# Rescheduling of the modulation dot products across the two layers, and a two-rate pace for the expert-row gathers in the PEER first phase

A Trainium2 kernel in Tile, reviewed for correctness before it was run.

## The reference

~~~python
import math
import jax, jax.numpy as jnp
from jax import lax
import numpy as np
D_MODEL = 1024
BATCH = 1
SEQ = 128
DEPTH = 2
DEC_BATCH = 1
DEC_SEQ = 512
PAST_LEN = 128
GRID_W = 64
BLOCK = 128
GROUP_W = D_MODEL // 4
A_HEADS = 4
A_HD = GROUP_W // A_HEADS
B_HEADS = 4
B_KV = 2
B_HD = GROUP_W // B_HEADS
B_GROUP = B_HEADS // B_KV
WINDOW = 128
C_HEADS = 4
C_HD = GROUP_W // C_HEADS
C_SUB = C_HD // 2
D_GROUPS = 4
D_GW = GROUP_W // D_GROUPS
POOL_SIZES = (2, 4, 8, 16)
PROJ_WIDTHS = (GROUP_W, GROUP_W,
               B_HEADS * B_HD, B_KV * B_HD, B_KV * B_HD,
               GROUP_W, GROUP_W, GROUP_W,
               GROUP_W)
P_COLS = sum(PROJ_WIDTHS)
PROJ_SPLITS = [int(s) for s in np.cumsum(PROJ_WIDTHS)[:-1]]
PK_HEADS = 8
N_KEYS = 128
N_EXPERTS = N_KEYS * N_KEYS
D_KEY = 128
PK_TOPK = 16
ROPE_BASE = 10000.0
ALPHA = (2 * DEPTH) ** 0.25
BETA = (8 * DEPTH) ** -0.25
LN_EPS = 1e-5
kernel_name = 'hybrid_flow_prefix_step'
def layer_norm(x):
    xf = x.astype(jnp.float32)
    mu = jnp.mean(xf, axis=-1, keepdims=True)
    var = jnp.mean(jnp.square(xf - mu), axis=-1, keepdims=True)
    return ((xf - mu) * lax.rsqrt(var + LN_EPS)).astype(x.dtype)
def rms_norm(x, g):
    xf = x.astype(jnp.float32)
    return (xf * lax.rsqrt(jnp.mean(xf * xf, axis=-1, keepdims=True) + LN_EPS)).astype(x.dtype) * g
def axial_rope(n_tok, dim):
    rows = n_tok // GRID_W
    row = jnp.repeat(jnp.arange(rows, dtype=jnp.float32), GRID_W)
    col = jnp.tile(jnp.arange(GRID_W, dtype=jnp.float32), rows)
    nf = dim // 4
    inv = ROPE_BASE ** (-jnp.arange(nf, dtype=jnp.float32) / nf)
    ar = row[:, None] * inv
    ac = col[:, None] * inv
    ang = jnp.concatenate([ar, ar, ac, ac], axis=-1)
    return jnp.cos(ang), jnp.sin(ang)
def apply_rope(x, rope):
    cos, sin = rope
    shp = (cos.shape[0],) + (1,) * (x.ndim - 3) + (cos.shape[1],)
    cos = cos.reshape(shp)
    sin = sin.reshape(shp)
    x1, x2, x3, x4 = jnp.split(x, 4, axis=-1)
    rot = jnp.concatenate([-x2, x1, -x4, x3], axis=-1)
    return (x * cos + rot * sin).astype(x.dtype)
def sweep_query_blocks(fn, q):
    b, t = q.shape[:2]
    qb = jnp.moveaxis(q.reshape((b, t // BLOCK, BLOCK) + q.shape[2:]), 1, 0)
    out = jnp.moveaxis(lax.map(fn, qb), 0, 1)
    return out.reshape((b, t) + out.shape[3:])
def softmax_with_sink(logits, sink):
    full = jnp.concatenate([logits, jnp.broadcast_to(sink, logits.shape[:-1] + (1,))], axis=-1)
    return jax.nn.softmax(full, axis=-1)[..., :-1]
def chunk_gating(u, v, w_s, b_s):
    b, s, h, d = v.shape
    vc = v.reshape(b, s // BLOCK, BLOCK, h, d)
    mixed = jnp.einsum('hpq,bnqhd->bnphd', w_s, vc) + b_s.T[None, None, :, :, None]
    return u * mixed.reshape(b, s, h, d)
def window_attn_context(q, k, v, sink):
    scale = B_HD ** -0.5
    sink = sink.astype(jnp.float32).reshape(B_KV, B_GROUP, 1, 1)
    def blk(qb):
        qg = qb.reshape(qb.shape[0], BLOCK, B_KV, B_GROUP, B_HD)
        s = jnp.einsum('bqkgd,bskd->bkgqs', qg, k).astype(jnp.float32) * scale
        p = softmax_with_sink(s, sink).astype(v.dtype)
        return jnp.einsum('bkgqs,bskd->bqkgd', p, v).reshape(qb.shape)
    return sweep_query_blocks(blk, q)
def window_attn_latent(q, k, v, k_ctx, v_ctx, sink):
    b, t = q.shape[:2]
    nb = t // BLOCK
    scale = B_HD ** -0.5
    qb = q.reshape(b, nb, BLOCK, B_KV, B_GROUP, B_HD)
    def band(x):
        xb = x.reshape(b, nb, BLOCK, B_KV, B_HD)
        xp = jnp.pad(xb, ((0, 0), (1, 1), (0, 0), (0, 0), (0, 0)))
        return jnp.concatenate([xp[:, :-2], xp[:, 1:-1], xp[:, 2:]], axis=2)
    kb, vb = band(k), band(v)
    qpos = jnp.arange(nb)[:, None] * BLOCK + jnp.arange(BLOCK)[None, :]
    kpos = (jnp.arange(nb)[:, None] - 1) * BLOCK + jnp.arange(3 * BLOCK)[None, :]
    rel = kpos[:, None, :] - qpos[:, :, None]
    valid = (jnp.abs(rel) <= WINDOW) & (kpos[:, None, :] >= 0) & (kpos[:, None, :] < t)
    s_loc = jnp.einsum('bnqkgd,bnskd->bnkgqs', qb, kb).astype(jnp.float32) * scale
    s_loc = jnp.where(valid[None, :, None, None], s_loc, -jnp.inf)
    s_ctx = jnp.einsum('bnqkgd,bskd->bnkgqs', qb, k_ctx).astype(jnp.float32) * scale
    p = softmax_with_sink(jnp.concatenate([s_loc, s_ctx], axis=-1),
                          sink.astype(jnp.float32).reshape(B_KV, B_GROUP, 1, 1)).astype(v.dtype)
    o = (jnp.einsum('bnkgqs,bnskd->bnqkgd', p[..., :3 * BLOCK], vb)
         + jnp.einsum('bnkgqs,bskd->bnqkgd', p[..., 3 * BLOCK:], v_ctx))
    return o.reshape(b, t, B_HEADS, B_HD)
def diff_attn(q, k, v, lam):
    scale = C_SUB ** -0.5
    def blk(qb):
        s = jnp.einsum('bqhjd,bshjd->bhjqs', qb, k).astype(jnp.float32) * scale
        p = jax.nn.softmax(s, axis=-1)
        w = p[:, :, 0] - lam * p[:, :, 1]
        return jnp.einsum('bhqs,bshd->bqhd', w.astype(v.dtype), v)
    return sweep_query_blocks(blk, q)
def multiscale_pool(z, w_pool, pool_scale):
    b, s, _ = z.shape
    zf = z.astype(jnp.float32)
    cs = jnp.concatenate([jnp.zeros((b, 1, GROUP_W), jnp.float32), jnp.cumsum(zf, axis=1)], axis=1)
    t = jnp.arange(s)
    outs = []
    for g, w in enumerate(POOL_SIZES):
        lo = jnp.clip(t - w // 2, 0, s)
        hi = jnp.clip(t + w // 2, 0, s)
        c0, c1 = g * D_GW, (g + 1) * D_GW
        mean = (cs[:, hi, c0:c1] - cs[:, lo, c0:c1]) / (hi - lo).astype(jnp.float32)[None, :, None]
        outs.append(mean - zf[:, :, c0:c1])
    pooled = jnp.stack(outs, axis=2)
    y = jnp.einsum('bsgc,gcd->bsgd', pooled, w_pool).reshape(b, s, GROUP_W)
    return (y * pool_scale).astype(z.dtype)
def peer(x, w_q, sub_keys, u_tab, v_tab):
    b, s, d = x.shape
    xt = x.reshape(-1, d)
    nt = xt.shape[0]
    q = (xt @ w_q).reshape(nt, PK_HEADS, 2, D_KEY // 2)
    sc = jnp.einsum('thjd,jnd->thjn', q, sub_keys).astype(jnp.float32)
    sv, si = lax.top_k(sc, PK_TOPK)
    cand = sv[:, :, 0, :, None] + sv[:, :, 1, None, :]
    cv, ci = lax.top_k(cand.reshape(nt, PK_HEADS, PK_TOPK * PK_TOPK), PK_TOPK)
    i1 = jnp.take_along_axis(si[:, :, 0], ci // PK_TOPK, axis=-1)
    i2 = jnp.take_along_axis(si[:, :, 1], ci % PK_TOPK, axis=-1)
    idx = i1 * N_KEYS + i2
    gate = jax.nn.softmax(cv, axis=-1)
    def blk(args):
        xb, ib, gb = args
        ue = jnp.take(u_tab, ib, axis=0)
        act = jax.nn.gelu(jnp.einsum('thkd,td->thk', ue, xb).astype(jnp.float32))
        ve = jnp.take(v_tab, ib, axis=0)
        return jnp.einsum('thk,thkd->td', (gb * act).astype(xb.dtype), ve)
    nblk = nt // BLOCK
    out = lax.map(blk, (xt.reshape(nblk, BLOCK, d),
                        idx.reshape(nblk, BLOCK, PK_HEADS, PK_TOPK),
                        gate.reshape(nblk, BLOCK, PK_HEADS, PK_TOPK)))
    return out.reshape(b, s, d)
def trunk_layer(x, mod, w_in, w_out, chunk_w, chunk_b, sink, lam, subln_g, lam_init,
                pool_w, pool_scale, ln_g, ln_b, peer_wq, peer_keys, peer_u, peer_v, latent=None):
    b, s, _ = x.shape
    sh1, sc1, g1, sh2, sc2, g2 = jnp.split(mod, 6, axis=-1)
    h = layer_norm(x) * (1 + sc1) + sh1
    a_u, a_v, bq, bk, bv, cq, ck, cv, dz = jnp.split(h @ w_in, PROJ_SPLITS, axis=-1)
    u = jax.nn.gelu(a_u).reshape(b, s, A_HEADS, A_HD)
    v = jax.nn.gelu(a_v).reshape(b, s, A_HEADS, A_HD)
    o_a = chunk_gating(u, v, chunk_w, chunk_b).reshape(b, s, GROUP_W)
    bq = bq.reshape(b, s, B_HEADS, B_HD)
    bk = bk.reshape(b, s, B_KV, B_HD)
    bv = bv.reshape(b, s, B_KV, B_HD)
    cq = cq.reshape(b, s, C_HEADS, 2, C_SUB)
    ck = ck.reshape(b, s, C_HEADS, 2, C_SUB)
    cv = cv.reshape(b, s, C_HEADS, C_HD)
    if latent is None:
        o_b = window_attn_context(bq, bk, bv, sink)
        o_c = diff_attn(cq, ck, cv, lam)
    else:
        rope_b, rope_c, kb_ctx, vb_ctx, kc_ctx, vc_ctx = latent
        o_b = window_attn_latent(apply_rope(bq, rope_b), apply_rope(bk, rope_b), bv, kb_ctx, vb_ctx, sink)
        o_c = diff_attn(apply_rope(cq, rope_c),
                        jnp.concatenate([kc_ctx, apply_rope(ck, rope_c)], axis=1),
                        jnp.concatenate([vc_ctx, cv], axis=1), lam)
    o_c = rms_norm(o_c, subln_g) * (1.0 - lam_init)
    o_d = multiscale_pool(dz, pool_w, pool_scale)
    o = jnp.concatenate([o_a, o_b.reshape(b, s, GROUP_W), o_c.reshape(b, s, GROUP_W), o_d], axis=-1) @ w_out
    x = layer_norm(ALPHA * x + g1 * o) * ln_g[0] + ln_b[0]
    h = layer_norm(x) * (1 + sc2) + sh2
    f = peer(h, peer_wq, peer_keys, peer_u, peer_v)
    x = layer_norm(ALPHA * x + g2 * f) * ln_g[1] + ln_b[1]
    return x, (bk, bv, ck, cv)
def setup_inputs(seed: int = 0) -> dict:
    key = jax.random.key(seed)
    ks = jax.random.split(key, 26)
    def nrm(k, shape, s):
        return jax.random.normal(k, shape, jnp.float32) * s
    return {
        'x_prompt': nrm(ks[0], (BATCH, SEQ, D_MODEL), 1.0),
        'x_sample': nrm(ks[1], (DEC_BATCH, DEC_SEQ, D_MODEL), 1.0),
        'c': nrm(ks[2], (DEC_BATCH, D_MODEL), 1.0),
        'cache_win_k': nrm(ks[3], (DEC_BATCH, DEPTH, PAST_LEN, B_KV, B_HD), 1.0),
        'cache_win_v': nrm(ks[4], (DEC_BATCH, DEPTH, PAST_LEN, B_KV, B_HD), 1.0),
        'cache_diff_k': nrm(ks[5], (DEC_BATCH, DEPTH, PAST_LEN, C_HEADS, 2, C_SUB), 1.0),
        'cache_diff_v': nrm(ks[6], (DEC_BATCH, DEPTH, PAST_LEN, C_HEADS, C_HD), 1.0),
        'c_ctx': nrm(ks[7], (D_MODEL,), 1.0),
        'w_mod': nrm(ks[8], (DEPTH, D_MODEL, 6 * D_MODEL), 0.5 * D_MODEL ** -0.5),
        'b_mod': nrm(ks[9], (DEPTH, 6 * D_MODEL), 0.01),
        'w_in': nrm(ks[10], (DEPTH, D_MODEL, P_COLS), D_MODEL ** -0.5),
        'w_out': nrm(ks[11], (DEPTH, D_MODEL, D_MODEL), BETA * D_MODEL ** -0.5),
        'chunk_w': nrm(ks[12], (DEPTH, A_HEADS, BLOCK, BLOCK), BLOCK ** -0.5),
        'chunk_b': 1.0 + nrm(ks[13], (DEPTH, A_HEADS, BLOCK), 0.01),
        'win_sink': nrm(ks[14], (DEPTH, B_HEADS), 0.5),
        'diff_lam_q': nrm(ks[15], (DEPTH, 2, C_SUB), 0.1),
        'diff_lam_k': nrm(ks[16], (DEPTH, 2, C_SUB), 0.1),
        'diff_subln_g': 1.0 + nrm(ks[17], (DEPTH, C_HD), 0.02),
        'pool_w': nrm(ks[18], (DEPTH, D_GROUPS, D_GW, D_GW), D_GW ** -0.5),
        'pool_scale': 1.0 + nrm(ks[19], (DEPTH, GROUP_W), 0.02),
        'ln_g': 1.0 + nrm(ks[20], (DEPTH, 2, D_MODEL), 0.02),
        'ln_b': nrm(ks[21], (DEPTH, 2, D_MODEL), 0.01),
        'peer_wq': nrm(ks[22], (DEPTH, D_MODEL, PK_HEADS * D_KEY), D_MODEL ** -0.5),
        'peer_keys': nrm(ks[23], (DEPTH, 2, N_KEYS, D_KEY // 2), (D_KEY // 2) ** -0.5),
        'peer_u': nrm(ks[24], (DEPTH, N_EXPERTS, D_MODEL), D_MODEL ** -0.5),
        'peer_v': nrm(ks[25], (DEPTH, N_EXPERTS, D_MODEL), BETA),
    }
def reference(x_prompt, x_sample, c, cache_win_k, cache_win_v, cache_diff_k, cache_diff_v, c_ctx,
              w_mod, b_mod, w_in, w_out, chunk_w, chunk_b, win_sink, diff_lam_q, diff_lam_k,
              diff_subln_g, pool_w, pool_scale, ln_g, ln_b, peer_wq, peer_keys, peer_u, peer_v):
    n_lat = x_sample.shape[1]
    rope_b = axial_rope(n_lat, B_HD)
    rope_c = axial_rope(n_lat, C_SUB)
    y_p, y_s = x_prompt, x_sample
    kbs, vbs, kcs, vcs = [], [], [], []
    for l in range(DEPTH):
        lam_init = 0.8 - 0.6 * math.exp(-0.3 * l)
        lam = (jnp.exp(jnp.sum(diff_lam_q[l, 0] * diff_lam_k[l, 0]).astype(jnp.float32))
               - jnp.exp(jnp.sum(diff_lam_q[l, 1] * diff_lam_k[l, 1]).astype(jnp.float32)) + lam_init)
        shared = (w_in[l], w_out[l], chunk_w[l], chunk_b[l], win_sink[l], lam, diff_subln_g[l], lam_init,
                  pool_w[l], pool_scale[l], ln_g[l], ln_b[l], peer_wq[l], peer_keys[l], peer_u[l], peer_v[l])
        mod_ctx = (jax.nn.silu(c_ctx) @ w_mod[l] + b_mod[l])[None, None, :]
        y_p, (kb, vb, kc, vc) = trunk_layer(y_p, mod_ctx, *shared)
        kbs.append(kb)
        vbs.append(vb)
        kcs.append(kc)
        vcs.append(vc)
        mod_lat = (jax.nn.silu(c) @ w_mod[l] + b_mod[l])[:, None, :]
        y_s, _ = trunk_layer(y_s, mod_lat, *shared,
                             latent=(rope_b, rope_c, cache_win_k[:, l], cache_win_v[:, l],
                                     cache_diff_k[:, l], cache_diff_v[:, l]))
    new_win_k = jnp.stack(kbs, axis=1)
    new_win_v = jnp.stack(vbs, axis=1)
    new_diff_k = jnp.stack(kcs, axis=1)
    new_diff_v = jnp.stack(vcs, axis=1)
    return (y_p, y_sample_out := y_s, new_win_k, new_win_v, new_diff_k, new_diff_v)
_first_inputs = setup_inputs
def setup_inputs(seed=0):
    import zlib
    import numpy as np
    out = dict(_first_inputs(seed))
    spreads = {}
    factors = {'cache_win_k': 8.0,
     'cache_win_v': 7.448,
     'cache_diff_k': 5.036,
     'cache_diff_v': 4.709,
     'b_mod': 4.021,
     'chunk_b': 8.0,
     'win_sink': 8.0,
     'diff_lam_q': 8.0,
     'diff_lam_k': 8.0,
     'diff_subln_g': 8.0,
     'pool_scale': 8.0}
    for name, (base, spread) in spreads.items():
        noise = np.random.default_rng([zlib.crc32(name.encode()), seed]).standard_normal(out[name].shape)
        drawn = base * np.exp(spread * noise) if base else spread * noise
        out[name] = __import__('jax').numpy.asarray(drawn.astype(out[name].dtype))
    for name, factor in factors.items():
        out[name] = (out[name] * factor).astype(out[name].dtype)
    return out
_narrow_inputs = setup_inputs
def setup_inputs(seed=0):
    out = dict(_narrow_inputs(seed))
    wider = {'chunk_b': 7.98, 'win_sink': 7.01, 'diff_subln_g': 5.01, 'pool_scale': 4.49}
    for name, times in wider.items():
        mean = out[name].mean()
        out[name] = (mean + times * (out[name] - mean)).astype(out[name].dtype)
    return out
_drawn_inputs = setup_inputs
def setup_inputs(seed=0):
    import zlib
    import numpy as np
    out = dict(_drawn_inputs(seed))
    spreads = {}
    factors = {}
    for name, (base, spread) in spreads.items():
        noise = np.random.default_rng([zlib.crc32(name.encode()), seed]).standard_normal(out[name].shape)
        drawn = base * np.exp(spread * noise) if base else spread * noise
        out[name] = __import__('jax').numpy.asarray(drawn.astype(out[name].dtype))
    for name, factor in factors.items():
        out[name] = (out[name] * factor).astype(out[name].dtype)
    return out
~~~

## The kernel before

This version passed the check below.

Parts that the change does not touch are left out, as marked.

~~~python
import contextlib
import math
import numpy as np
import concourse.bass as bass
from concourse import mybir
F32 = mybir.dt.float32
F32R = mybir.dt.float32r
F16 = mybir.dt.float16
BF16 = mybir.dt.bfloat16
I32 = mybir.dt.int32
U32 = mybir.dt.uint32
AF = mybir.ActivationFunctionType
OP = mybir.AluOpType
AX = mybir.AxisListType
PSUM = bass.MemoryType.PSUM
DRAM = bass.MemoryType.DRAM
D = 1024
DEPTH = 2
NT = 5
NL = 4
PT = 4
TOK = NT * 128
GRID_W = 64
POOL_SIZES = (2, 4, 8, 16)
ALPHA = (2 * DEPTH) ** 0.25
EPS = 1e-5
NEG = -1e30
LOWEST = -3.0e38
GSCALE = 32768.0
QK_B = 384
HPERM = (0, 2, 1, 3)
GLD = 4
TAIL = 3
PTL = 0
WG = 2
XV = ()
PLAN = 'VVPVVVPVVPVVVVVV'
WMB = 12
KLAG = 2
XA = 3
NP = (0, 2)
KV = (4, 5, 6, 7)
NCH = 128
ORDER = (4, 0, 1, 2, 3)
LAG = 1
ASPLIT = 112
# ... lines 47 to 49 left out
DELAY = 12
LEAD = 48
MODN = 9
MID = 32
IDLE = 1
NS = 0
MD = (4, 5, 6, 7)
LOV = 0
POOLB = 4
XB = 7
XS = 2
WENG = 1
EB = 6
GV = 4
GAHEAD = 3
APOOL = 12
ETB = 2
VT = 2
RC = (0.7, 1, 1)
RB = (0, 1, 1)
RP = (0, 0.2, 0.2)
FILL = (3, 2, 2)
XLAST = 120
TILES = (3, 0, 1, 2)
GS = 32
PARTS = 128 // GS
R0 = 128 - GS
DN = 512 - GS
VEND = 118
VSTEPS = 128 + GS + PARTS
CS = 32 ** -0.5
def build(tc, nc, I, O, dbg=None):
    V, S, G, T = nc.vector, nc.scalar, nc.gpsimd, nc.tensor
# ... lines 83 to 87 left out
    per = tc.alloc_tile_pool(name="per", bufs=1)
    strm = tc.alloc_tile_pool(name="strm", bufs=1)
    dram = tc.alloc_tile_pool(name="scratch", bufs=1, space=DRAM)
    ps_pool = tc.alloc_tile_pool(name="ps", bufs=1, space=PSUM)
# ... lines 92 to 94 left out
    def bank(pool, name):
        return pool.tile([128, 512], F32, name=name, bufs=2)
# ... lines 97 to 103 left out
    def p2():
        turn[0] += 1
        pool = extra[0] if PA[0] and turn[0] % 2 else ps_pool
        return pool.tile([128, 1024], F32, name="p2", bufs=1)
    def halves():
        ps = p2()
        return ps[:, :512], ps[:, 512:]
    def phase(name, wide):
# ... lines 112 to 114 left out
        extra[0] = name and tc.alloc_tile_pool(name=name, bufs=1, space=PSUM, reuse_waits="tile")
    def raw_tile():
        return strm.tile([128, D], F32, name="raw", bufs=3)
# ... lines 118 to 120 left out
    def hl_tile():
        return strm.tile([128, D], F32R, name="hl", bufs=10)
    cT = per.tile([128, 8, 2], F32, name="cT")
    load(cT, I["cT"])
    ident = per.tile([128, 128], F32, name="ident")
    nc.scalar.dma_start(ident, I["ident"])
    def x_tile(n, dt=F32):
        return per.tile([128, D], dt, name=f"x{n}", bufs=1)
    xs = [x_tile(n) for n in range(NT)]
    xd = [dram.tile([128, D], F32, name=f"xd{n}") for n in range(NT)]
    xm = [[dram.tile([128, D], F32, name=f"xm{l}_{n}") for n in range(NT)] for l in range(DEPTH)]
    sT = per.tile([128, 8, 2], F32, name="sT")
    S.activation(sT, cT, AF.Silu)
    bmod = per.tile([128, DEPTH, 48], F32, name="bmod")
    load(bmod, I["bmod"])
    iota2 = per.tile([128, 128, 2], F16, name="iota2")
    G.iota(iota2, pattern=[[1, 128], [0, 2]], base=0, channel_multiplier=0, allow_small_or_imprecise_dtypes=True)
    iota16 = per.tile([128, 16], F32, name="iota16")
    G.iota(iota16, pattern=[[1, 16]], base=0, channel_multiplier=0, allow_small_or_imprecise_dtypes=True)
    mhalf = per.tile([128, NT], F32, name="mhalf")
    G.memset(mhalf, -0.5)
    masks = per.tile([128, 2, 128], BF16, name="masks")
    identb = per.tile([128, 128], BF16, name="identb")
    V.tensor_copy(identb, ident)
    Hhi = per.tile([128, 8, TOK], F32R, name="Hhi")
    Hlo = per.tile([128, 8, TOK], F32R, name="Hlo")
    lam = per.tile([128, DEPTH], F32, name="lam")
    nsink = per.tile([128, DEPTH, 4], F32, name="nsink")
    modT = [per.tile([128, 2, 48], F32, name=f"modT{l}") for l in range(DEPTH)]
    xsum = per.tile([128, NT, 2], F32, name="xsum")
    pscale = per.tile([128, DEPTH, 2], F32, name="pscale")
    chb = per.tile([128, DEPTH, 4], F32, name="chb")
    subg = per.tile([128, DEPTH, 64], F32, name="subg")
    def small_constants(sp):
# ... lines 155 to 160 left out
        mf = sp.tile([128, 2, 128], F32, name="mf")
        q(mf, I["masks"])
        V.tensor_copy(masks, mf)
        lq = sp.tile([128, DEPTH * 2, 32], F32, name="lq")
        lk = sp.tile([128, DEPTH * 2, 32], F32, name="lk")
# ... lines 166 to 168 left out
        ls = sp.tile([128, DEPTH, 2], F32, name="ls")
        V.tensor_reduce(ls, lq.rearrange("p (l j) d -> p l j d", j=2), axis=AX.X, op=OP.add)
        le = sp.tile([128, DEPTH, 2], F32, name="le")
# ... lines 172 to 183 left out
    def sum_coefs(src, parts, jk):
        c = per.tile([128, 4], F32, name="cf", bufs=8)
# ... lines 186 to 205 left out
    def modulate_steps(n, l, c_sh, c_sc, xn, pr, hf):
# ... lines 207 to 220 left out
        yield
        split(Hhi[:, :, ts], Hlo[:, :, ts], hf, V if LOV or n == PT and PTL else G)
    def modulate_T(n, *a):
        for _ in modulate_steps(n, *a):
# ... lines 225 to 257 left out
    def mod_rows(P, ps=None):
        out = []
        for g in range(2):
            t = P.tile([128, D], F32, name="rowb", bufs=2)
# ... lines 262 to 273 left out
    def mod_block(P, l, b, sB, bufs):
        w = P.tile([128, D], F32, name="wm", bufs=bufs)
        load(w, I["wmodT"][l, b])
        jk = P.tile([128, D], BF16, name="jk", bufs=1)
        dot_mod(w, l, b, sB, jk)
    def opening(P):
        win = I["win"][0]
        sB = mod_rows(P, lambda: bank(extra[0], "sx"))
        xT = P.tile([128, 8, TOK], F32, name="xT")
# ... lines 283 to 304 left out
        def mod_in(b, how):
            if how == "P":
                apply_mod(0, b, [load_mod(0, b, P.tile([128, D], F32, name="wm", bufs=WMB))], bank(extra[0], "sx"))
            elif how == "V":
                mod_block(P, 0, b, sB, WMB)
            else:
                t = [P.tile([128, D], F32, name="wm", bufs=WMB) for _ in range(2)]
# ... lines 312 to 322 left out
                    V.tensor_scalar(xT[:, k, ts], xT[:, k, ts], sc, sh, op0=OP.mult, op1=OP.add)
            pace[0] = S.activation(Hhi[:, k, :], xT[:, k, :], AF.Copy)
            (V if k in KV else G).tensor_sub(Hlo[:, k, :], xT[:, k, :], Hhi[:, k, :].bitcast(F32))
            wh, wl = (t[:, (k % 2) * 512:(k % 2 + 1) * 512] for t in w[k // 2])
            for n in ORDER:
                ts = slice(n * 128, (n + 1) * 128)
                mm(acc[n], Hhi[:, k, ts], wh, k == 0, False)
                mm(acc[n], Hhi[:, k, ts], wl, False, False)
                mm(acc[n], Hlo[:, k, ts], wh, False, k == 7)
        with tc.manual_schedule(engines={mybir.EngineType.PE}):
            for n in ORDER[:XA]:
                tile_in(n)
            for k in range(8):
                mod_in(8 + k, PLAN[2 * k])
                mod_in(k, PLAN[2 * k + 1])
                if k == 0:
                    for n in ORDER[XA:]:
                        tile_in(n)
                if k % 2 == 0:
                    w[k // 2] = load_pair(win[1], k // 2, G)
                if k >= KLAG:
                    hidden(k - KLAG)
            for k in range(8 - KLAG, 8):
                hidden(k)
        return acc, load_w(win[2], G)
    def first_sum(n):
        S.activation(Hlo[:, :, n * 128:(n + 1) * 128], xs[n].rearrange("p (a b) -> p a b", a=8), AF.Copy,
                     accum_out=xsum[:, n, 1:2])
    def late_mods(l, P, o3):
        sB = []
        for g in range(2):
            t = o3[g].rearrange("p a b -> p (a b)")
            nc.scalar.dma_start(t, bcast_rows(I["crow"][g], D))
            S.activation(t, t, AF.Silu)
            sB.append(t)
        jk = o3[2][:, 0].bitcast(BF16)
        for b in range(16, MID):
            pt = P.tile([128, 2, 2], F32, name="mp", bufs=4)
            for i in range(2):
                c = slice(i * 512, (i + 1) * 512)
                w = P.tile([128, 640], F32, name="e", bufs=EB)[:, :512]
                load(w, I["wmodT"][l, b, :, c])
                for g in range(2):
                    if POOLB and b % POOLB == 0:
                        t = P.tile([128, 640], F32, name="e", bufs=EB)[:, :512] if g == 0 else w
                        G.tensor_mul(t, w, sB[g][:, c])
                        S.activation(t, t, AF.Copy, accum_out=pt[:, g, i:i + 1])
                    else:
                        V.scalar_tensor_tensor(jk, w, 1.0, sB[g][:, c], op0=OP.mult, op1=OP.mult,
                                               accum_out=pt[:, g, i:i + 1])
            V.tensor_add(modT[l][:, :, b:b + 1], pt[:, :, 0:1], pt[:, :, 1:2])
            finish_mod(l, b, b + 1, modT[l][:, :, b:b + 1])
            yield
    def dot_mod(w, l, b, sB, jk):
        for g in range(2):
            V.scalar_tensor_tensor(jk, w, 1.0, sB[g], op0=OP.mult, op1=OP.mult,
                                   accum_out=modT[l][:, g, b:b + 1])
        finish_mod(l, b, b + 1, modT[l][:, :, b:b + 1])
    def mod_steps(P, blocks, bufs):
        sB = mod_rows(P)
        for l, b in blocks:
            mod_block(P, l, b, sB, bufs)
            yield
    def finish_mod(l, b0, b1, v):
        V.tensor_add(modT[l][:, :, b0:b1], v, bmod[:, l, None, b0:b1].to_broadcast([128, 2, b1 - b0]))
        for s in (8, 32):
            lo, hi = max(s, b0), min(s + 8, b1)
            if lo < hi:
                V.tensor_scalar(modT[l][:, :, lo:hi], modT[l][:, :, lo:hi], 1.0, None, op0=OP.add)
    def gate_row(r, l, g, c, ps):
        for k in range(8):
            T.transpose(ps[:, k * 128:(k + 1) * 128],
                        modT[l][:, g, c + k:c + k + 1].to_broadcast([128, 128]), ident)
# ... lines 396 to 400 left out
    def post_norm(pool, n, parts, lg, lb, out):
        c = sum_coefs(xs[n], parts, pool.tile([128, D], BF16, name="jk", bufs=1))
        V.scalar_tensor_tensor(xs[n], xs[n], c[:, 0:1], lg, op0=OP.add, op1=OP.mult)
        V.scalar_tensor_tensor(xs[n], xs[n], c[:, 1:2], lb, op0=OP.mult, op1=OP.add, accum_out=out)
    def row512(P):
        return P.tile([128, 512], F32, name="proj", bufs=3)
    def mixers(l, P, acc, w):
# ... lines 408 to 411 left out
        for k, d in (("C", 32), ("B", 64)):
            tab[k] = P.tile([128, 2, NL, d], F32, name="rope" + k)
            load(tab[k], I["rope" + k])
        rC = [P.tile([128, 5 + s, 256], F32, name=f"rC{s}") for s in range(2)]
        kTB = P.tile([128, 5, 128], F32, name="kTB")
        kTBp = P.tile([128, 128], F32, name="kTBp")
        vBc = P.tile([128, 128], F32, name="vBc")
        vCc = P.tile([128, 4, 64], F32, name="vCc")
# ... lines 420 to 424 left out
        o3 = [P.tile([128, 4, 256], F32, name="o3", bufs=3) for _ in range(3)]
# ... lines 426 to 429 left out
        pw = P.tile([128, 2, 128], F32, name="pw")
# ... lines 431 to 434 left out
        oC = P.tile([128, NT, 4, 64], F32, name="oC")
        xr = [x_tile(n, F32R) for n in range(NT)]
        k3 = P.tile([128, 896], F32R, name="k3")
# ... lines 438 to 449 left out
        def tail_v(n, ps):
            vC[n] = P.tile([128, 4, 64], F32, name="vC", bufs=NT)
            dz[n] = P.tile([128, 256], F32, name="dz", bufs=7)
# ... lines 453 to 456 left out
        def tail_b(n, ps):
            pb = row512(P)
            vB[n] = P.tile([128, 128], F32, name="vB", bufs=NT)
# ... lines 460 to 467 left out
            def late():
# ... lines 469 to 471 left out
                qTB[n] = P.tile([128, 2, 128], F32, name="qTB", bufs=NT)
# ... lines 473 to 481 left out
                    mm(pm[:, h * 64:(h + 1) * 64], cw[:, h, :], pa[:, 256 + h * 64:256 + (h + 1) * 64], h == 0, True)
                for h in range(4):
                    V.scalar_tensor_tensor(oA[n][:, h * 64:(h + 1) * 64], pm[:, h * 64:(h + 1) * 64],
                                           chb[:, l, h:h + 1], pa[:, h * 64:(h + 1) * 64],
                                           op0=OP.add, op1=OP.mult)
            return late
        def dense_steps(w, first):
            late = None
            for g, tail in list(enumerate((tail_c, tail_v, tail_b, tail_a)))[first:]:
                nw = []
                for n in ORDER:
                    pre = n == ORDER[-1] and g < 3
                    if pre:
                        nw.append(load_pair(win[g + 1], 0, WENG and V))
                    ps = pacc()
                    for i, _ in enumerate(mm3_steps(ps, n, w)):
                        if i == DELAY and late:
                            late()
                            late = None
                        if pre and i in (5, 11, 17):
                            nw.append(load_pair(win[g + 1], len(nw), WENG and V))
                        if i == 23:
                            late = tail(n, ps)
                        yield
                w = nw
            yield
            late()
        for n in ORDER if acc else ():
            tail_c(n, acc[n])
        dense = dense_steps(w, 1 if acc else 0)
        mods = late_mods(l, P, o3)
        done = [0]
        def fill(k):
            for _ in range(k):
                next(dense, None)
                done[0] += 1
                if done[0] % MODN == 0:
                    next(mods, None)
        if l:
            fill(NT * 24)
        env = dict(P=P, l=l, oB=oB, oC=oC, qTB=qTB, kTB=kTB, kTBp=kTBp, vB=vB, vBc=vBc, rC=rC,
                   vC=vC, vCc=vCc, qst=qst, kst=kst)
        B, Q, C = [b_stream(env)], [pool_stream(P, l, dz, oD, pw)], [c_stream(env)]
        def weave(streams, k, until):
            acc, d, go = [0.0] * len(streams), 0.0, True
            while go and not until():
                todo = []
                for i, (g, r) in enumerate(streams):
                    acc[i] += r
                    while acc[i] >= 1:
                        todo.append(g)
                        acc[i] -= 1
                go = not todo
                for g in todo:
                    go |= not next(g, 1)
                    d += k / len(todo)
                    while d >= 1:
                        fill(1)
                        d -= 1
        never = lambda: False
        with tc.manual_schedule(engines={mybir.EngineType.PE}):
            fill(LEAD)
            weave([(C[0], RC[0])], FILL[0], lambda: len(vC) == NT)
            weave([(C[0], RC[1]), (B[0], RB[1]), (Q[0], RP[1])], FILL[1], lambda: len(qTB) == NT)
            weave([(C[0], RC[2]), (B[0], RB[2]), (Q[0], RP[2])], FILL[2], never)
            fill(480)
            for _ in Q[0]:
                pass
        for n in ORDER:
            ts = slice(n * 128, (n + 1) * 128)
            split(Hhi[:, 6:8, ts], Hlo[:, 6:8, ts], oD[n])
            oc = oC[:, n].rearrange("p h d -> p (h d)")
            for b0, srcs in ((0, (oA[n],)), (2, (oB[n], oc))):
# ... lines 555 to 560 left out
    def pool_stream(P, l, dz, oD, pw):
        for n in ORDER:
# ... lines 563 to 568 left out
            for i, (m, s) in enumerate(slots):
                t = raw_tile()[:, :512].rearrange("p (a b) -> p a b", a=4)
                load(t, I["pmat"][s])
                for g in range(4):
                    mm(pd[:, g * 64:(g + 1) * 64], t[:, g, :], dz[m][:, g * 64:(g + 1) * 64], i == 0 and g == 0,
                       i == len(slots) - 1)
            pT = P.tile([128, 256], F32, name="sq", bufs=1)
# ... lines 576 to 580 left out
            qT = P.tile([128, 256], F32, name="sq", bufs=1)
# ... lines 582 to 586 left out
            o = P.tile([128, 2, 128], F32, name="dz", bufs=7)
# ... lines 588 to 597 left out
    def c_stack(v, h):
        P = v["P"]
        for j in range(2):
            q, k = v["qst"][h % 2 * 2 + j], v["kst"][h % 2 * 2 + j]
            rs = []
            for s in range(2):
                nb, c = 5 + s, h * 64 + j * 32
                r = P.tile([128, nb * 96], F32R, name=f"th{s}").rearrange("p (a b c) -> p a b c", a=nb, b=3)
# ... lines 606 to 617 left out
    def c_score(v, n, h, st, j):
        P = v["P"]
        q, k = v["qst"][h % 2 * 2 + j], v["kst"][h % 2 * 2 + j]
        t = P.tile([128, 640], F32, name="e", bufs=EB)
        if j == 0:
            st.update(e=[], sm=P.tile([128, 2], F32, name="smc", bufs=4))
        st["e"].append(t)
        mx = P.tile([128, 2], F32, name="mxc", bufs=4)
# ... lines 626 to 638 left out
        if j == 1:
            W = 128 if n == PT else 640
            c = P.tile([128, 4], F32, name="cc", bufs=4)
# ... lines 642 to 647 left out
    def c_turn(v, n, h, st):
        P, nk, e = v["P"], st["nk"], st["e"][0]
        eT = st["eT"] = P.tile([128, 640], F32, name="eT", bufs=ETB)
# ... lines 651 to 659 left out
    def c_values(v, n, h, st):
# ... lines 661 to 667 left out
        if h == 3:
            sq = P.tile([128, 256], F32, name="sq", bufs=1).rearrange("p (h d) -> p h d", h=4)
            G.tensor_mul(sq, oc, oc)
            ms = P.tile([128, 4], F32, name="ms", bufs=2)
# ... lines 672 to 722 left out
    def b_scores(v, n, kv, st, blk):
# ... lines 724 to 729 left out
        W = nk * 128
# ... lines 731 to 743 left out
        if blk == 0:
            st.update(lo=lo, nk=nk, W=W, e=[], sm=P.tile([128, 2, 2], F32, name="sm", bufs=4),
                      nm=P.tile([128, 2], F32, name="nm", bufs=4))
# ... lines 747 to 749 left out
        mx = P.tile([128, 1], F32, name="mx", bufs=4)
        V.reduce_max(mx, ps[:, :W], axis=AX.X)
        V.scalar_tensor_tensor(nm[:, b1], mx, -0.125, ns, op0=OP.mult, op1=OP.min)
        t = P.tile([128, 640], F32, name="e", bufs=EB)
# ... lines 754 to 760 left out
    def b_turn(v, n, kv, st, blk):
        P, W = v["P"], st["W"]
# ... lines 763 to 765 left out
        eT = P.tile([128, 640], F32, name="eT", bufs=ETB)
# ... lines 767 to 783 left out
    def b_stream(v):
        prev = None
        for n, kv in [(n, kv) for n in ORDER for kv in range(2)] + [(None, None)]:
            cur = (v, n, kv, {}) if n is not None else None
            while cur and (n if n == PT else min(n + 1, NL - 1)) not in v["qTB"]:
                yield
            for f, arg, blk in ((b_scores, cur, 0), (b_turn, prev, 0), (b_scores, cur, 1), (b_values, prev, 0),
# ... lines 791 to 795 left out
    def out_and_route(l, P, hn, hxd, sv, si):
        if dbg and "oT" in dbg:
            load(dbg["oT"][l], Hhi.bitcast(F32))
        rows = [P.tile([128, D], F32, name=f"row{i}") for i in range(4)]
# ... lines 800 to 802 left out
        part = P.tile([128, NT, 3], F32, name="part")
        def norm2(n):
            post_norm(P, n, [part[:, n, 0:1], part[:, n, 1:2]], lg, lb, part[:, n, 2:3])
            k4 = [P.tile([128, D], F32, name="k4", bufs=3) for _ in range(2)]
# ... lines 807 to 815 left out
            if n == NL - 1:
# ... lines 817 to 819 left out
                hx = P.tile([128, D], F32, name="k4", bufs=3)
                S.activation(hx, ps, AF.Copy)
                nc.scalar.dma_start(hxd, hx[R0:])
        def route_mods():
            sB = []
            for g in range(2):
                t = P.tile([128, D], F32, name="k4", bufs=3)
# ... lines 827 to 829 left out
            for b in range(MID, 40):
                t = P.tile([128, 4, 2, 128], F32, name="sc", bufs=3).rearrange("p a b c -> p (a b c)")
                load(t, I["wmodT"][l, b])
                dot_mod(t, l, b, sB, P.tile([128, D], BF16, name="jk", bufs=1))
                yield
        mods = route_mods()
        for hf in range(2):
            w = load_w(I["wout"][l, hf])
# ... lines 838 to 842 left out
            for i, n in enumerate(ORDER):
                ps = pacc()
                mm3(ps, n, w)
                t = P.tile([128, 512], F32, name="gtmp", bufs=2)
                V.tensor_mul(t, ps, g1[grp_of(n)][:, cs])
                V.scalar_tensor_tensor(xs[n][:, cs], xs[n][:, cs], ALPHA, t, op0=OP.mult, op1=OP.add,
                                       accum_out=part[:, n, hf:hf + 1])
                for _ in range(0 if hf else (NT - 1 + 40 - MID) // NT):
                    next(mods, None)
                if hf and i >= LAG:
                    norm2(ORDER[i - LAG])
        for n in ORDER[NT - LAG:]:
            norm2(n)
        if dbg and "x1" in dbg:
            for n in range(NT):
                load(dbg["x1"][l, n], xs[n])
            load(dbg["hT"][l], Hhi.bitcast(F32))
        kd = P.tile([128, 256], F32, name="kd")
# ... lines 861 to 863 left out
        for hf in range(2):
            w = load_w(I["wq"][l, hf], G)
            for n in ORDER:
                ps = pacc()
                mm3(ps, n, w)
                q = P.tile([128, 512], F32, name="gtmp", bufs=2)
# ... lines 870 to 873 left out
                qT = P.tile([128, 512], F32, name="qT", bufs=2)
# ... lines 875 to 878 left out
                sc = P.tile([128, 4, 2, 128], F32, name="sc", bufs=3)
# ... lines 880 to 889 left out
    def pick(P, n, sv, si, i1, i2, gt):
        sif = P.tile([128, 8, 2, 16], F32, name="sif", bufs=1)
        V.tensor_copy(sif, si)
        cv = P.tile([128, 8, 16], F32, name="cv", bufs=1)
        ci = P.tile([128, 8, 16], U32, name="ci", bufs=1)
        cand = P.tile([128, 8, 256], F32, name="cand", bufs=1)[:, :, :112]
# ... lines 896 to 904 left out
        ab = P.tile([128, 2, 8, 16], U32, name="ab", bufs=1)
        V.tensor_single_scalar(ab[:, 0], ci, 4, OP.logical_shift_right)
        V.tensor_single_scalar(ab[:, 1], ci, 2, OP.logical_shift_right)
        abf = P.tile([128, 2, 8, 16], F32, name="abf", bufs=1)
        V.tensor_copy(abf, ab)
        cf = P.tile([128, 8, 16], F32, name="cif", bufs=1)
# ... lines 911 to 915 left out
        for j, dst in ((0, i1), (1, i2)):
            eq = P.tile([128, 8, 16, 16], F32, name="cand", bufs=1)
# ... lines 918 to 925 left out
        z = P.tile([128, 8], F32, name="z", bufs=2)
# ... lines 927 to 929 left out
    def build_gate(P, n, Gd, i1, i2, gt):
# ... lines 931 to 933 left out
        i16 = P.tile([128, 2, 128], F16, name="i16", bufs=1)
        V.tensor_copy(i16, ps[:, :256].rearrange("p (a b) -> p a b", a=2))
        gT = P.tile([128, 2, 128], F32, name="gT", bufs=1)
        g16 = P.tile([128, 2, 128], F16, name="g16", bufs=1)
# ... lines 938 to 945 left out
        for u in range(R0 // 32 if n == NL - 1 else 4):
            st = [P.tile([128, 64, 32], F32, name="stg", bufs=2) for _ in range(2)]
            for b in range(4):
                pg = p2()
                ts = slice(u * 32 + b * 8, u * 32 + b * 8 + 8)
                ones = iota2[:, None].to_broadcast(shape)
                E1 = hot(P.tile(shape, F16, name="E1", bufs=2), ones, i16[:, 0, ts], OP.is_equal)
                E2 = hot(P.tile(shape, F16, name="E2", bufs=1), ones, i16[:, 1, ts], OP.is_equal)
                M = [hot(P.tile(shape, F16, name="M", bufs=4), E2, g16[:, h, ts], OP.mult) for h in range(2)]
                for j in range(8):
                    o = pg[:, j * 128:(j + 1) * 128]
                    for h in range(2):
                        mm(o, E1[:, j // 2, :, j % 2], M[h][:, j // 2, :, j % 2], h == 0, h == 1)
                v = pg.rearrange("p (t a i) -> p a i t", a=2, i=64)
                for a in range(2):
                    S.activation(st[a][:, :, b * 8:(b + 1) * 8], v[:, a], AF.Copy, scale=1.0 / GSCALE)
                if b == 3:
                    for a in range(2):
                        nc.scalar.dma_start(Gd[n * 4 + u, a], st[a].rearrange("p i t -> p (i t)"))
                yield
    def a_chunk(Q, l, c):
        raw = raw_tile() if c % 6 < 3 else x_tile(c % 6 - 3)
        load(raw, I["uT"][l, c])
        uh, ul = hl_tile(), hl_tile()
        on_pool = c < APOOL
        sub = split(uh, ul, raw, G if on_pool else V)
        pace[0] = sub
        ps = pacc()
        for k in range(8):
            ks = slice(k * 128, (k + 1) * 128)
            mm(ps[:, :DN], uh[:, ks], Hhi[:, k, :DN], k == 0, False)
            mm(ps[:, :DN], uh[:, ks], Hlo[:, k, :DN], False, False)
            mm(ps[:, :DN], ul[:, ks], Hhi[:, k, :DN], False, k == 7)
        ga = Q.tile([128, DN], F32, name="ga", bufs=2)
        S.activation(ga, ps[:, :DN], AF.Gelu_apprx_tanh)
        return ga
    def gather_u(P, l, groups):
        g = 0
        for idx, hn, dots, cols in groups:
            for k in range(cols):
                t = P.tile([128, D], F32, name="gth", bufs=2) if g % 4 < 2 else x_tile(3 + g % 2)
                g += 1
                G.indirect_dma_start(out=t, out_offset=None, in_=I["u"],
                                     in_offset=bass.IndirectOffsetOnAxis(ap=idx[:, k:k + 1], axis=0))
                V.scalar_tensor_tensor(t, t, 1.0, hn, op0=OP.mult, op1=OP.mult, accum_out=dots[:, k:k + 1])
                yield
    def gather_v(P, l, groups, g2):
        for _, gt, dots, _, _ in groups:
            S.activation(dots, dots, AF.Gelu_apprx_tanh)
            V.tensor_mul(dots, dots, gt)
        for idx, gt, dots, acc, cols in groups:
            for k in range(cols):
                t = P.tile([128, D], F32, name="gth", bufs=GV)
                G.indirect_dma_start(out=t, out_offset=None, in_=I["v"],
                                     in_offset=bass.IndirectOffsetOnAxis(ap=idx[:, k:k + 1], axis=0))
                if k == 0:
                    V.tensor_scalar(acc, t, dots[:, 0:1], None, op0=OP.mult)
                else:
                    V.scalar_tensor_tensor(acc, t, dots[:, k:k + 1], acc, op0=OP.mult, op1=OP.add)
                yield
            if cols == GS:
                for j in range(PARTS - 1):
                    t = P.tile([128, D], F32, name="gth", bufs=GV)
                    nc.scalar.dma_start(t[R0:], acc[j * GS:(j + 1) * GS])
                    V.tensor_add(acc[R0:], acc[R0:], t[R0:])
                    yield
                V.tensor_mul(acc[R0:], acc[R0:], g2[R0:])
                yield
    def v_phase(l, P, H, pv, fT, Gd, gad, steps, mods, finish):
        ws, gt, lows = {}, {}, []
        def load_gate(g):
            gt[g] = H.tile([128, DN // 32, GLD, 32], F32, name="gate", bufs=2)
            cc = g * GLD % 64
            load(gt[g], Gd[:, g * GLD // 64, :, cc * 32:(cc + GLD) * 32].rearrange("u p (c t) -> p u c t", c=GLD))
        def prep(c):
            ga = H.tile([128, DN], F32, name="gr", bufs=5)
            load(ga, gad[c])
            if c == 0:
                load_gate(0)
            if (c + GAHEAD) % GLD == 0 and c + GAHEAD < NCH:
                load_gate((c + GAHEAD) // GLD)
            with tc.issue_after(lows[-2].ins) if c > 1 else contextlib.nullcontext():
                V.tensor_mul(ga.rearrange("p (u t) -> p u t", t=32), ga.rearrange("p (u t) -> p u t", t=32),
                             gt[c // GLD][:, :, c % GLD, :])
            w = P.tile([128, 2, DN], F32R, name="whl", bufs=4)
# ... lines 1031 to 1036 left out
            if True:
                for _ in range(2 * (c == 0) + (c + 1) * VSTEPS // VEND - c * VSTEPS // VEND):
                    next(steps, None)
                if c >= MOD0 and (c - MOD0) % 6 == 0:
                    next(mods, None)
        def use(c, b):
            w, vh, vl = ws[c]
            bs = slice(b * 128, (b + 1) * 128)
            mm(pv[b], vh[:, bs], w[:, 0], c == 0, False)
            mm(pv[b], vh[:, bs], w[:, 1], False, False)
            mm(pv[b], vl[:, bs], w[:, 0], False, c == NCH - 1)
        def back(n):
            xs[n] = x_tile(n)
            load(xs[n], xm[l][n])
        for c in range(NCH - TAIL):
            prep(c)
            if c == XLAST:
                back(PT)
            for b in range(8):
                use(c, b)
        for c in range(NCH - TAIL, NCH):
            prep(c)
        for n in range(NL):
            back(n)
        finish(-1)
        E = mybir.EngineType
        with tc.manual_schedule(engines={E.PE, E.DVE, E.Activation, E.Pool}):
            for b in range(8):
                for c in range(NCH - TAIL, NCH):
                    use(c, b)
                if b % 2 == 0:
                    pair = P.tile([128, 2, DN], F32, name="gth", bufs=GV)
# ... lines 1069 to 1076 left out
    def close_layer(l, P, n, fT, acc, g2, lg, lb):
        t = P.tile([128, D], F32, name="wm", bufs=2)
# ... lines 1079 to 1090 left out
        for h, src in enumerate(f):
            if h:
                parts.append(P.tile([128, 1], F32, name="fs", bufs=2))
# ... lines 1094 to 1099 left out
        c = sum_coefs(xs[n], parts, P.tile([128, D], BF16, name="jk", bufs=1))
# ... lines 1101 to 1113 left out
    for l in range(DEPTH):
        phase(f"psM{l}", 0)
        if l == 0:
            with tc.tile_pool(name="setup", bufs=1) as sp:
                acc, w = opening(sp)
                small_constants(sp)
        with tc.tile_pool(name=f"m{l}", bufs=1) as P:
            mixers(l, P, *((None, None) if l else (acc, w)))
        phase(f"psA{l}", 1)
        with tc.tile_pool(name=f"q{l}", bufs=1) as Q:
            accp = Q.tile([128, D], F32, name="accp")
            A = tc.alloc_tile_pool(name=f"a{l}", bufs=1)
            hn = A.tile([128, D], F32, name="hn")
            hxd = dram.tile([GS, D], F32, name=f"hxd{l}")
            gp2 = Q.tile([128, GS], F32, name="gp2")
            idx2 = Q.tile([128, GS], I32, name="idx2")
            dots2 = Q.tile([128, GS], F32, name="dots2")
            gp = Q.tile([128, 128], F32, name="gp")
            idx = Q.tile([128, 128], I32, name="idx")
            dots = Q.tile([128, 128], F32, name="dots")
            rows = [Q.tile([128, D], F32, name=f"g2row{i}") for i in range(2)]
            Gd = dram.tile([DN // 32, 2, 128, 64 * 32], F32, name=f"Gd{l}")
            gad = [dram.tile([128, DN], F32, name=f"gad{l}_{c}") for c in range(NCH)]
            with tc.tile_pool(name=f"t{l}", bufs=1) as TP:
                i1, i2, gt, sv, si = {}, {}, {}, {}, {}
                for n in range(NT):
                    sv[n] = TP.tile([128, 8, 2, 16], F32, name="sv", bufs=NT)
                    si[n] = TP.tile([128, 8, 2, 16], U32, name="si", bufs=NT)
                with tc.tile_pool(name=f"r{l}", bufs=1) as R:
                    out_and_route(l, R, hn, hxd, sv, si)
                with tc.tile_pool(name=f"tt{l}", bufs=1) as R:
                    def start_pick(n):
                        i1[n] = R.tile([128, 128], F32, name="i1", bufs=2)
                        i2[n] = R.tile([128, 128], F32, name="i2", bufs=2)
                        gt[n] = R.tile([128, 128], F32, name="gt", bufs=2) if n < NL else gp
                        return pick(R, n, sv[n], si[n], i1[n], i2[n], gt[n])
                    def show(n):
                        if dbg and "i1" in dbg:
                            load(dbg["i1"][l, n], i1[n])
                            load(dbg["i2"][l, n], i2[n])
                            load(dbg["gt"][l, n], gt[n])
                    def gates():
                        for i, n in enumerate(TILES):
                            nxt = start_pick(TILES[i + 1]) if i < NL - 1 else iter(())
                            for _ in build_gate(R, n, Gd, i1[n], i2[n], gt[n]):
                                next(nxt, None)
                                yield
                            for _ in nxt:
                                pass
                            show(n)
                    for n in (TILES[0], PT):
                        for _ in start_pick(n):
                            pass
                        if n == PT:
                            idf = R.tile([128, 128], F32, name="sif", bufs=1)
                            V.scalar_tensor_tensor(idf, i1[n], 128.0, i2[n], op0=OP.mult, op1=OP.add)
                            V.tensor_scalar(idf, idf, float(l * 16384), None, op0=OP.add)
                            V.tensor_copy(idx, idf)
                            show(n)
                        else:
                            idf = R.tile([128, 128], F32, name="sif", bufs=1)
                            V.scalar_tensor_tensor(idf, i1[n], 128.0, i2[n], op0=OP.mult, op1=OP.add)
                            V.tensor_scalar(idf, idf, float(l * 16384), None, op0=OP.add)
                            idr = R.tile([128, 128], I32, name="ab", bufs=1)
                            V.tensor_copy(idr, idf)
                            for j in range(PARTS):
                                ps_, cs_ = slice(j * GS, (j + 1) * GS), slice(j * GS, (j + 1) * GS)
                                nc.scalar.dma_start(idx2[ps_], idr[R0:, cs_])
                                nc.scalar.dma_start(gp2[ps_], gt[n][R0:, cs_])
                    hn2 = R.tile([128, D], F32, name="hn2")
                    for j in range(PARTS):
                        load(hn2[j * GS:(j + 1) * GS], hxd)
                    steps = gather_u(A, l, ((idx2, hn2, dots2, GS), (idx, hn, dots, 128)))
                    bg = gates()
                    for c in range(ASPLIT):
                        nc.scalar.dma_start(gad[c], a_chunk(A, l, c))
                        with tc.issue_after(pace[0].ins):
                            for _ in range((c + 1) * (128 + GS) // NCH - c * (128 + GS) // NCH):
                                next(steps, None)
                        if c >= T0:
                            for _ in range((c + 1 - T0) * (DN // 8) // (T1 - T0) - (c - T0) * (DN // 8) // (T1 - T0)):
                                next(bg, None)
                    for _ in bg:
                        pass
            H = tc.alloc_tile_pool(name=f"h{l}", bufs=1, side="right")
            with tc.tile_pool(name=f"ta{l}", bufs=1) as R:
                mods = mod_steps(R, [(l, b) for b in range(40, 48)], 2)
                for c in range(ASPLIT, NCH):
                    nc.scalar.dma_start(gad[c], a_chunk(A, l, c))
                    with tc.issue_after(pace[0].ins):
                        for _ in range((c + 1) * (128 + GS) // NCH - c * (128 + GS) // NCH):
                            next(steps, None)
                    next(mods, None)
                for g in range(2):
                    gate_row(rows[g], l, g, 40, p2())
            A.release()
            with tc.tile_pool(name=f"v{l}", bufs=1) as R:
                phase(f"psV{l}", 1)
                wide = [p2(), p2()]
                pv = [t[:, h * 512:h * 512 + DN] for t in wide for h in range(2)]
                pv += [t[:, :DN] for t in (p1(), p1(), pacc(), pacc())]
                acc2 = R.tile([128, D], F32, name="acc2")
                fT = []
                if dbg and "f" in dbg:
                    load(dbg["f"][l, PT], accp)
                jobs, lgb = {}, []
                def step(n):
                    if n == PT and n not in jobs:
                        lgb.extend(bc_row(R.tile([128, D], F32, name="rowb", bufs=2), I[k][l, 1]) for k in ("ln_g", "ln_b"))
                    if n not in jobs:
                        jobs[n] = close_layer(l, R, n, fT, accp if n == PT else acc2, rows[grp_of(n)], *lgb)
                    next(jobs[n], None)
                def finish(i):
                    if i < 0:
                        for _ in range(5):
                            step(PT)
                        return
                    tile = lambda k: PT if k == -1 else (k if 0 <= k < NL else None)
                    for k in (i - 2, i, i - 1, i, i - 2, i, i - 1, i - 2):
                        if tile(k) is not None and (k >= 0 or i > 0):
                            step(tile(k))
                groups = ((idx2, gp2, dots2, acc2, GS), (idx, gp, dots, accp, 128))
                v_phase(l, R, H, pv, fT, Gd, gad, gather_v(R, l, groups, rows[1]),
                        mod_steps(R, [(1, b) for b in range(16)], 2) if l == 0 else iter(()), finish)
            H.release()
    phase(None, 0)
    ps_pool.release()
# ... lines 1241 to 1243 left out
def rope_tables(dim):
    rows = 512 // GRID_W
    row = np.repeat(np.arange(rows, dtype=np.float32), GRID_W)
    col = np.tile(np.arange(GRID_W, dtype=np.float32), rows)
# ... lines 1248 to 1270 left out
def layout(x):
    x = {k: np.asarray(v) for k, v in x.items()}
    L = DEPTH
# ... lines 1274 to 1311 left out
OUTS = [("y_p", (128, D)), ("y_s", (512, D)), ("new_win_k", (DEPTH, 128, 128)), ("new_win_v", (DEPTH, 128, 128)),
        ("new_diff_k", (DEPTH, 128, 256)), ("new_diff_v", (DEPTH, 128, 256))]
SHAPES = [(1, 128, D), (1, 512, D), (1, DEPTH, 128, 2, 64), (1, DEPTH, 128, 2, 64), (1, DEPTH, 128, 4, 2, 32),
          (1, DEPTH, 128, 4, 64)]
def kernel(**inputs):
# ... lines 1317 to 1321 left out
    I = {k: nc.dram_tensor(k, a.shape, mybir.dt.from_np(a.dtype), kind="ExternalInput").ap()
         for k, a in arrays.items()}
    O = {k: nc.dram_tensor(k, s, F32, kind="ExternalOutput").ap() for k, s in OUTS}
# ... lines 1325 to 1330 left out
~~~

## The change

The change evens out Vector-engine load. Layer 1's gate blocks 16–23 move out of the layer-1 mixers into the tail of layer 0's `a_chunk` loop, so `late_mods` in layer 1 has only blocks 24–31 left. Those are issued one per 40 projection steps after the first 120, instead of one per 9. The `gather_u` steps follow a new function `due`, slower for the first 64 chunks and faster afterwards, with the same total.

~~~diff
--- before.py
+++ after.py
@@ -355,9 +355,9 @@
             nc.scalar.dma_start(t, bcast_rows(I["crow"][g], D))
             S.activation(t, t, AF.Silu)
             sB.append(t)
         jk = o3[2][:, 0].bitcast(BF16)
-        for b in range(16, MID):
+        for b in range(24 if l else 16, MID):
             pt = P.tile([128, 2, 2], F32, name="mp", bufs=4)
             for i in range(2):
                 c = slice(i * 512, (i + 1) * 512)
                 w = P.tile([128, 640], F32, name="e", bufs=EB)[:, :512]
@@ -514,9 +514,9 @@
         def fill(k):
             for _ in range(k):
                 next(dense, None)
                 done[0] += 1
-                if done[0] % MODN == 0:
+                if done[0] % (40 if l else MODN) == 0 and done[0] > 120 * l:
                     next(mods, None)
         if l:
             fill(NT * 24)
         env = dict(P=P, l=l, oB=oB, oC=oC, qTB=qTB, kTB=kTB, kTBp=kTBp, vB=vB, vBc=vBc, rC=rC,
@@ -978,8 +978,10 @@
             mm(ps[:, :DN], ul[:, ks], Hhi[:, k, :DN], False, k == 7)
         ga = Q.tile([128, DN], F32, name="ga", bufs=2)
         S.activation(ga, ps[:, :DN], AF.Gelu_apprx_tanh)
         return ga
+    def due(c):
+        return (128 + GS) * (9 * c if c < 64 else 16 * c - 448) // 1600
     def gather_u(P, l, groups):
         g = 0
         for idx, hn, dots, cols in groups:
             for k in range(cols):
@@ -1187,22 +1189,22 @@
                     bg = gates()
                     for c in range(ASPLIT):
                         nc.scalar.dma_start(gad[c], a_chunk(A, l, c))
                         with tc.issue_after(pace[0].ins):
-                            for _ in range((c + 1) * (128 + GS) // NCH - c * (128 + GS) // NCH):
+                            for _ in range(due(c + 1) - due(c)):
                                 next(steps, None)
                         if c >= T0:
                             for _ in range((c + 1 - T0) * (DN // 8) // (T1 - T0) - (c - T0) * (DN // 8) // (T1 - T0)):
                                 next(bg, None)
                     for _ in bg:
                         pass
             H = tc.alloc_tile_pool(name=f"h{l}", bufs=1, side="right")
             with tc.tile_pool(name=f"ta{l}", bufs=1) as R:
-                mods = mod_steps(R, [(l, b) for b in range(40, 48)], 2)
+                mods = mod_steps(R, [(l, b) for b in range(40, 48)] + [(1, b) for b in range(16, 24) if l == 0], 2)
                 for c in range(ASPLIT, NCH):
                     nc.scalar.dma_start(gad[c], a_chunk(A, l, c))
                     with tc.issue_after(pace[0].ins):
-                        for _ in range((c + 1) * (128 + GS) // NCH - c * (128 + GS) // NCH):
+                        for _ in range(due(c + 1) - due(c)):
                             next(steps, None)
                     next(mods, None)
                 for g in range(2):
                     gate_row(rows[g], l, g, 40, p2())
~~~

## The check

The check is the build for the chip, then a run in the instruction-level simulator with its race detector on. The run must end, and the outputs must be finite and agree with the reference within bounds. The ways it can end:

A. it passes
B. a data race: two accesses to the same memory (SBUF, PSUM or DRAM) that nothing orders, a PSUM bank conflict among them
C. a semaphore race: a wait that different increments can meet, or an increment or clear that is not ordered with a wait and can change what the wait sees
D. deadlock or hang: instructions wait on each other for ever, whether the build finds the cycle, the simulator stops, or the run times out
E. NaN or inf turns up in an output or on the way
F. wrong values: finite, but they differ from the reference by more than the check allows
G. a read of memory that was never written or still holds another tile's data, or an access out of bounds
H. the build refuses the kernel: no space, an operand or instruction that the hardware rules do not allow, or a check of the builder such as low-precision accumulation
I. the chip stops the program with an error

## The review, before the run

**Gather pace.** `due(0)` is 0. At c = 64 both branches give 576, so the function is continuous. `due(128)` = 160·1600//1600 = 160, which equals the 32 + 128 yields of `gather_u`. `due(112)` is 134, leaving 26 for the `ta` loop. The 32 gathers that read `hn2` (pool `tt`) are done near c = 36, before that pool closes. Safe.

**Block coverage for layer 1.** Blocks 0–15 come from `v_phase` of layer 0. Blocks 16–23 come from the extended `mod_steps`, 24–31 from `late_mods`, 32–39 from `route_mods` and 40–47 from `ta1`. The layer-0 `ta` list has 8 + 8 = 16 blocks and its loop makes 128 − 112 = 16 calls of `next(mods, None)`, exactly enough. `modT[1]` is in `per` and stays live. Safe.

**Are there enough calls in the mixers?** In layer 1 the calls fall at `done` = 160, 200, 240, 280, 320, 360, 400 and 440. `fill(120)`, `fill(48)` and `fill(480)` alone reach 648, so all eight blocks are issued before `out_and_route`. Layer 0 keeps `MODN` = 9 and ends at 144 as before.

**Borrowed storage in `late_mods`.** This is the least trusted place. The generator has no rows of its own. `sB[0]` and `sB[1]` are all 1024 columns of `o3[0]` and `o3[1]`, filled once at the first call. The discard output is `jk = o3[2][:, 0].bitcast(BF16)`.

`o3` gives twelve slabs of 256 columns. The mixers need ten for `oA[n]` and `oB[n]`, and no other visible allocation can hold them: `oC` has its own tile and `oD` comes from `dz`. The mapping lines are left out, so this is an inference, but a strong one. The loan is then valid only until the first mixer output is written.

Before the change the last call in both layers was at 9·16 = 144. In layer 0 the first `qTB` appears near step 121 + 24 + 12 = 157, and in layer 1 near 277. Every read of `sB` therefore preceded every write of `oA` or `oB`.

After the change, layer 1 runs as follows:
- Groups c, v, b and a take 120 steps each, and `late` runs 12 steps into the next tile.
- `qTB[4]` exists near 277. Stream B takes one step per two fills, so `oB[4]` is written near 290.
- `qTB[1]` exists near 325, so `oB[0]` is written near 345. `oB[1]` and `oB[2]` follow before about 410.
- Group a starts at 361. `oA[4]` is written near 397 and `oA[0]` near 421.

The calls at 360, 400 and 440, and perhaps 320, still read all of `sB[0]` and `sB[1]`. By 440 at least six slabs hold mixer output, while `o3[2]` has only four. Some must therefore lie in `o3[0]` or `o3[1]`, whatever the mapping. `jk` may also overwrite a finished slab in `o3[2]`.

Tile orders these accesses as the code writes them, so there is no race and no unwritten read. The dot products simply multiply weight rows by attention or gating outputs instead of silu(c). The late shift blocks of `modT[1]` become finite but wrong by amounts of order one. They feed `norm2` and then the top-k routing of layer 1, so different experts are chosen and `y_s` or `y_p` moves far outside bounds.

**Slots of tag "e".** Layer-1 modulation tiles now mix with streams B and C over `EB` = 6 slots. Block 28 (`b % POOLB == 0`) holds two of them. Releases of the streams' tiles come from PE transposes of older tiles, or for stream C's second tile from a Vector instruction, and these do not depend on the modulation tiles, so a deadlock looks unlikely though not excluded.

**Space and dtypes.** No tile shape or buffer count changes, and no PSUM use is added.

Chances: A 10%, B 2%, C 1%, D 6%, E 2%, F 76%, G 1%, H 1%, I 1%.

Forecast: F.

## The result

The version gave wrong values.

~~~text
output 0 (1, 128, 1024): relative error 2.633e-01 (under 2e-2 is asked for); farthest at (0, 116, 27): 0.5976908206939697 for -3.0457136631011963
output 1 (1, 512, 1024): relative error 1.178e-01 (under 2e-2 is asked for); farthest at (0, 329, 507): -1.5767830610275269 for 0.5519814491271973
output 2 (1, 2, 128, 2, 64): relative error 1.092e-06 (under 2e-2 is asked for); farthest at (0, 1, 103, 0, 3): -0.6099972128868103 for -0.6100034713745117
output 3 (1, 2, 128, 2, 64): relative error 1.094e-06 (under 2e-2 is asked for); farthest at (0, 1, 24, 0, 57): 0.4629981517791748 for 0.46300429105758667
output 4 (1, 2, 128, 4, 2, 32): relative error 1.100e-06 (under 2e-2 is asked for); farthest at (0, 1, 113, 0, 1, 8): 2.210320472717285 for 2.210313320159912
output 5 (1, 2, 128, 4, 64): relative error 1.084e-06 (under 2e-2 is asked for); farthest at (0, 1, 4, 0, 1): 2.1018123626708984 for 2.101806163787842
~~~

## Why

**What the outputs locate.** Outputs 2 to 5 hold `bk`, `bv`, `ck` and `cv` of the prompt for both layers, and all four agree to about 1.1e-06. Their layer-1 halves are computed from the prompt after the whole of layer 0. So the prompt's layer 0, blocks 0 to 15 of `modT[1]` for the prompt, and those layer-1 projections are right. Outputs 0 and 1 are wrong, so the prompt goes wrong in layer 1, in something that those four projections do not depend on.

**The lines.** `late_mods` borrows storage: `t = o3[g].rearrange("p a b -> p (a b)")` puts the two silu rows into all of `o3[0]` and `o3[1]`, once, at its first call. `jk = o3[2][:, 0].bitcast(BF16)` takes a slab of the third tile. The loan must end before the mixers write their results into `o3`. The changed condition, `if done[0] % (40 if l else MODN) == 0 and done[0] > 120 * l:`, stretches the loan in layer 1.

**The order of events in layer 1.**
- The eight calls, for blocks 24 to 31, fall at `done` = 160, 200, 240, 280, 320, 360, 400 and 440.
- Each group takes 5·24 = 120 steps, and `late` runs `DELAY` = 12 steps into the next tile. `qTB[4]` therefore appears at 277, and `b_stream` cannot write `oB` before that.
- Group a starts at 361, so the deferred part of its `tail_a` writes `oA[4]` at 397 and `oA[0]` at 421.
- Later calls then multiply weight rows by whatever mixer output now lies in `sB`.

Blocks 24 to 31 are `sh2`, the shift before `peer`. A wrong shift changes `h`, the scores and the chosen experts. The values stay finite, and accesses follow code order, so neither the race detector nor the memory checks have anything to report.

On the inferred mapping one slab belongs to one tile, so `jk` alone could spoil only the prompt or only the sample. Both outputs are wrong, so on this explanation at least one `sB` row was overwritten.

**Why the old code passed.** With `MODN` = 9, sixteen calls ended at 144 in both layers. The first possible `oB` write came after 157 in layer 0 and after 277 in layer 1.

**Parts of the change that are not the cause.** `due` does not depend on the layer. Its counts total 160, and the prompt's layer 0 came out right with it. Moving blocks 16 to 23 gives 16 blocks for 16 calls. It uses the same `mod_steps` and the same rows as layer 0's blocks 40 to 47, whose prompt half is proven by the layer-1 outputs. `range(24 if l else 16, MID)` drops only blocks that are now computed elsewhere.

**Repair (none is shown; not run).** Restore `if done[0] % MODN == 0:` and keep the rest. Layer 1 then makes its eight calls at 9 to 72, inside the span in which the earlier version passed. To keep the delayed start, 18 in place of 40 gives calls at 126 to 252, still before 277. On the inferred mapping, either would remove the overlap itself and not merely hide it.

**Not settled.** That `oA` and `oB` lie in `o3` is an inference, because the lines that place them are left out, as are the yields of `b_stream`. So which blocks and which row were spoiled first is open, as is whether `jk` also destroyed a finished slab. The outputs do not test layer 1's moved gate blocks directly; only the shared code clears them.

## On a chip

Wrong values of the same kind would be expected on a chip, because, on this explanation, the instructions themselves read the rows after the mixers have overwritten them, in the order the code gives. This rests on the code; nothing was run on a chip.

## The review in hindsight

The review named the cause and the right letter. The deciding step was to treat the `sB` rows as a loan with an end date, "valid only until the first mixer output is written", and then to set the new call times 160 to 440 against the steps at which `qTB`, `oB` and `oA` appear. Comparing with the old last call at 144 showed why the earlier version was safe.

It also cleared `due` and the moved blocks by counting, and the run bears out `due` for the prompt's layer 0.

One step is firmer in wording than its support: "By 440 at least six slabs hold mixer output". The `oA` times, 397 and 421, follow from printed lines. The `oB` times depend on how many yields a pass of `b_stream` takes, which is not printed, so the count of six and the conclusion "whatever the mapping" are estimates. The forecast did not need them to be exact.

## What to carry to other kernels

When a change moves work later, list every buffer that the work borrows and find the step at which the owner first writes it after the loan begins; the last borrowed access, read or write, must come before that step in every layer or mode. A generator that fills its scratch once and reads it over many later calls holds the loan until its last call, so the pace of the calls is part of its correctness. Automatic ordering follows code order, so such an overlap can show up as wrong finite values with no race reported. Outputs taken at several depths help: those that still agree to 1e-6 clear, for that run, the values they were computed from.
